# A change to a kernel

A Trainium2 kernel in raw Bass. Each change is traced through the code before it is run; then its result is given, and at the end why.

## The inputs

From the reference program:

~~~python
D_MODEL = 1024
BATCH = 1
SEQ = 256
DEPTH = 2
CHUNK = 64
N_A_LAYERS = DEPTH // 2
N_B_LAYERS = DEPTH - N_A_LAYERS
SSM_EXPAND = 2
D_INNER = SSM_EXPAND * D_MODEL
SSM_HEAD_DIM = 64
SSM_HEADS = D_INNER // SSM_HEAD_DIM
SSM_GROUPS = 8
SSM_HEADS_PER_GROUP = SSM_HEADS // SSM_GROUPS
D_STATE = 128
D_CONV = 4
CONV_DIM = D_INNER + 2 * SSM_GROUPS * D_STATE
D_IN_PROJ = 2 * D_INNER + 2 * SSM_GROUPS * D_STATE + SSM_HEADS
DT_MIN = 1e-3
DT_MAX = 1e-1
SB_HEADS = 16
SB_HEAD_DIM = D_MODEL // SB_HEADS
SB_WIDTH = SB_HEADS * SB_HEAD_DIM
Q_BLOCK = 128
D_FF = 4 * D_MODEL
DEEPNORM_ALPHA = (2 * DEPTH) ** 0.25
DEEPNORM_BETA = (8 * DEPTH) ** -0.25
LN_EPS = 1e-5
RMS_EPS = 1e-5
DEPTH_2 = 1
H_A = 8
HD_A = 64
W_A = H_A * HD_A
MOBA_BLOCK = 256
MOBA_TOPK = 3
Q_CHUNK = 64
NUM_BUCKETS = 32
MAX_EXACT = NUM_BUCKETS // 2
MAX_DISTANCE = 128
H_B = 4
HD_B = 128
W_B = H_B * HD_B
CONV_K = 4
DN_CHUNK = 64
N_GROUPS = 4
EXPERTS_PER_GROUP = 8
TOPK_IN_GROUP = 2
D_FF_EXPERT = 256
def setup_inputs(seed=0):
    out = dict(first_inputs(seed))
    for name, value in second_inputs(seed + 1).items():
        if name != "x":
            out[name + "_2"] = value
    return out
def setup_inputs(seed=0):
    import zlib
    import numpy as np
    out = dict(_drawn_inputs(seed))
    spreads = {}
    factors = {'ssm_conv_b': 3.473,
     'rel_bias_2': 3.225,
     'final_norm_w_2': 7.716,
     'norm1_w_2': 8.0,
     'norm2_w_2': 5.204,
     'b_mod_2': 3.135,
     'onorm_w_2': 8.0,
     'b_rg_2': 8.0,
     'b_re_2': 45.626}
    for name, (base, spread) in spreads.items():
        noise = np.random.default_rng([zlib.crc32(name.encode()), seed]).standard_normal(out[name].shape)
        drawn = base * np.exp(spread * noise) if base else spread * noise
        out[name] = jnp.asarray(drawn.astype(out[name].dtype))
    for name, factor in factors.items():
        out[name] = (out[name] * factor).astype(out[name].dtype)
    return out
~~~

## The kernel

This version passes the check below. Parts that the changes do not touch are left out, as marked.

~~~python
from contextlib import ExitStack
import concourse.bass as bass
from concourse import mybir
F32 = mybir.dt.float32
F32R = mybir.dt.float32r
ACT = mybir.ActivationFunctionType
ALU = mybir.AluOpType
AX_X = mybir.AxisListType.X
P = 128
T = 256
TT = T // P
D = 1024
KD = D // P
ALPHA = 4.0 ** 0.25
LN_EPS = 1e-5
RMS_EPS = 1e-5
EPS2 = 1e-6
NEG = -1e30
D_INNER = 2048
XT_TILES = D_INNER // P
GROUPS = 8
PAIRS = 16
CHUNKS = 16
SB_PAIRS = 8
EXPERTS = 32
H_A = 8
H_B = 4
UNIT = 2048
RING = 6
AHEAD = 4
COUNTS = [("in", 24), ("out", 8), ("mod0", 4), ("mlp0", 32), ("mod1", 4), ("k", 4), ("q", 4), ("v", 4), ("o", 4),
          ("mod2", 4), ("mlp1", 32), ("mod3", 4), ("qa", 2), ("ka", 2), ("va", 2), ("conv2", 6), ("zb", 2), ("gate", 8),
          ("mod4", 4), ("up_a", 2), ("up_b", 2), ("wout2", 4), ("mod5", 4), ("moe", 96)]
FIRST = {}
_n = 0
for _name, _count in COUNTS:
    FIRST[_name] = _n
    _n += _count
UNITS = _n
CONST = {}
_n = 0
for _name, _count in [("ident", 128), ("anti", 128), ("triu_ones", 256), ("mask_neg", 256), ("later", 128),
                      ("before", 128), ("rank", 8)]:
    CONST[_name] = (_n, _n + _count)
    _n += _count
CONST_W = _n
COLS = {}
_n = 0
for _name, _count in [("conv_w", 128), ("conv_b", 32), ("skip", 16), ("norm_w", 16), ("conv2_w", 48), ("c", 8)]:
    COLS[_name] = (_n, _n + _count)
    _n += _count
COLS_W = _n
ROWS = {}
_n = 0
for _name, _count in [("dt_bias", 32), ("a_log", 32), ("a_log2", 4), ("dt_bias2", 4), ("onorm", 128),
                      ("b_route", 36)]:
    ROWS[_name] = (_n, _n + _count)
    _n += _count
# ... lines 59 to 65 stand in the diff
    _down = 24 * ((_e - 1) // 8) + (3 * _n + 1 if _n else 23)
    MOE_ORDER += ([24 * _g + max(3 * _n - 1, 0), 24 * _g + max(3 * _n, 1)] if _e < 32 else []) + [_down]
COUNT = dict(COUNTS)
MLP_ORDER = [0, 1, 3, 2]
for _e in range(3, 16):
    MLP_ORDER += [2 * _e - 1, 2 * _e - 2]
MLP_ORDER += [30, 31]
STAGE = {"vkq": [("v", 0), ("v", 1), ("v", 2), ("k", 0), ("q", 0), ("v", 3)] + [(n, k) for k in range(1, 4) for n in ("k", "q")],
         "o": [("o", n) for n in (0, 2, 1, 3)],
         "moe": [("moe", n) for n in MOE_ORDER], "mlp0": [("mlp0", n) for n in MLP_ORDER],
         "mlp1": [("mlp1", n) for n in MLP_ORDER]}
STAGES_IN_ORDER = ("in", "out", "mlp0", "vkq", "o", "mlp1", "va", "zb", "qa", "ka", "conv2", "gate", "up_a", "up_b",
                   "wout2", "moe")
ORDER = [u for name in STAGES_IN_ORDER
         for u in (STAGE[name] if name in STAGE else [(name, n) for n in range(COUNT[name])])]
UNITS = len(ORDER)
PLACE = {u: p for p, u in enumerate(ORDER)}
def at(name, n=0):
    return PLACE[name, n]
def gate_up_at(e, half):
    g, n = divmod(e, 8)
    return at("moe", 24 * g + (half if n == 0 else 3 * n - 1 + half))
def down_at(e):
    g, n = divmod(e, 8)
    return at("moe", 24 * g + (3 * n + 4 if n < 7 else 23))
def gated_by(e, nt):
    return 2 + nt * e if e >= 0 else 0
CONV_HALVES = (1, 1, 2, 1, 1, 2, 1, 1)
CONV_IN_HEAD = {1: 1, 2: 2, 4: 3, 5: 4, 7: 5}
def up_at(m, e):
    return at(f"mlp{m}", max(2 * e - 1, 0))
def mlp_down_at(m, e):
    return at(f"mlp{m}", 2 * e + 2 if e < CHUNKS - 1 else 31)
def kq_at(i):
    return at(("k", "q")[i % 2], i // 2)
O_BANKS = ((5, 1), (0, 3))
DENSE = (4, 3)
def wait(eng, sem, value):
    if isinstance(value, int) and value <= 0:
        return
    eng.wait_ge(sem, value)
class Steps:
    def __init__(self, eng, sem):
        self.eng, self.sem, self.n = eng, sem, 0
    def __call__(self, instruction):
        self.n += 1
        instruction.then_inc(self.sem, 1)
        self.eng.wait_ge(self.sem, self.n)
def build(nc, x, weights, small, consts, levels, onehot, cols, rows, ln_rows, rms_rows, b_mod, rel_bias, out):
    with ExitStack() as ctx:
        def mem(name, kib, shape, dt=F32):
            return nc.alloc_sbuf_tensor_at(name, shape, dt, offset=16512 + int(kib * 1024))
        def sem(name):
            return ctx.enter_context(nc.semaphore(name))
        ctx.enter_context(nc.sbuf_tensor("arena", [P, 212800 // 4], F32))
        PS = ctx.enter_context(nc.psum_tensor("banks", [P, 8, 512], F32))
        table_dram = nc.dram_tensor("bias_table", (H_A, TABLE_W), F32)
        h_dram = nc.dram_tensor("h_rows", (T, D), F32)
        raw = [mem(f"raw{j}", 16 * j, [P, UNIT]) for j in range(RING)]
        lo = [mem(f"w_lo{j}", 16 * j, [P, UNIT], F32R) for j in range(RING)]
        hi = [mem(f"w_hi{j}", 16 * j + 8, [P, UNIT], F32R) for j in range(RING)]
        h = mem("h", 96, [P, TT, D])
        hTh = mem("hT_hi", 104, [P, KD, T], F32R)
        hTl = mem("hT_lo", 112, [P, KD, T], F32R)
        const = mem("const", 120, [P, CONST_W])
        col = mem("col", 124.25, [P, COLS_W])
        row = mem("row", 125.25, [P, ROWS_W])
        tiny = mem("tiny", 126.25, [P, 384])
        ln_row = mem("ln_gain_bias", 128, [P, 2, D])
        ident = const[:, slice(*CONST["ident"])]
        anti = const[:, slice(*CONST["anti"])]
        triu_ones = const[:, slice(*CONST["triu_ones"])]
        triu, ones = triu_ones[:, 0:128], triu_ones[:, 128:256]
        mask_neg = const[:, slice(*CONST["mask_neg"])]
        later = const[:, slice(*CONST["later"])]
        before = const[:, slice(*CONST["before"])]
        rank = const[:, slice(*CONST["rank"])]
        cc = {n: col[:, a:b] for n, (a, b) in COLS.items()}
        rr = {n: row[:, a:b] for n, (a, b) in ROWS.items()}
        stats = tiny[:, 0:24].rearrange("p (t c s) -> p t c s", t=2, c=2)
# ... lines 146 to 257 left out
        S = Signals()
        raw_ready = [S[f"raw_ready{j}"] for j in range(RING)]
        def bank(n, m=1):
# ... lines 261 to 282 left out
        def _(act):
# ... lines 284 to 290 left out
            def tr_high(r, n, bank):
                act.wait_ge(S["tr_done"], 4 * r + n + 1)
                A(hTh[:, 4 * (n % 2):4 * (n % 2) + 4, n // 2 * P:(n // 2 + 1) * P], tr_bank(n, bank), ACT.Copy
                  ).then_inc(S["tr_hi"], 1)
# ... lines 295 to 599 left out
            def group_high(g, half, bank=7):
                act.wait_ge(S["tr_done"], 28 + 2 * g + half + 1)
                A(hgh[g % 2][:, 4 * half:4 * half + 4, :], tr_bank(0, bank), ACT.Copy).then_inc(S["tr_hi"], 1)
# ... lines 603 to 642 left out
            with act.If(crowd <= CROWD):
# ... lines 644 to 650 left out
        def _(pe):
# ... lines 652 to 1129 left out
            pe.wait_ge(S["yb_lo"], 2)
            pe.wait_ge(S["gate_read"], 8)
            last_two(lambda n, t: tile_N(at("up_b", n), t, tiles(ybTh, ybTl), 0, 4,
                                         [[PS[:, 4 + 2 * n + b, :] for b in range(TT)]], True, True))
            def wout2_tile(n, t):
                pe.wait_ge(S["tr_lo"], 20 + 2 * t + n % 2 + 1)
                return tile_N(at("wout2", n), t, hT, 4 * (n % 2), 4, [[PS[:, 2 * (n // 2) + c, :] for c in range(TT)]],
                              n % 2 == 0, n % 2 == 1)
            to_T_tile(5, 0, mm_a, 20, 0)
            wout2_tile(0, 0)
            wout2_tile(1, 0)
            to_T_tile(5, 1, mm_a, 20, 0)
            wout2_tile(2, 0)
            wout2_tile(3, 0).then_inc(S["tile_done"], 1)
            for n in range(2):
                wout2_tile(n, 1).then_inc(S["unit_done"], 1)
            to_T_tile(6, 0, hn, 24, 0)
            for n in range(2, 4):
                wout2_tile(n, 1).then_inc(S["unit_done"], 1)
            def logits(t):
                pe.wait_ge(S["tr_lo"], 24 + 2 * t + 2)
                return small_tile(PS[:, 0, 64 * t:64 * t + 36], t, 40, 36)
            def dense(half, t):
                return tile_N(gate_up_at(0, half), t, hT, 4 * half, 4, [[PS[:, b, :] for b in DENSE]], half == 0,
                              half == 1)
            logits(0)
            dense(0, 0)
            to_T_tile(6, 1, hn, 24, 0)
            dense(1, 0)
            logits(1).then_inc(S["small_mm"], 1)
            dense(0, 1).then_inc(S["unit_done"], 1)
            dense(1, 1).then_inc(S["unit_done"], 1)
            pe.wait_ge(S["rt_done"], 1)
            oh = route[:, 0, :, 0:4]
            mm(PS[:, 2, 0:4], before, oh[:, 0, :], start=True, stop=True)
            mm(PS[:, 2, 4:8], ones, oh[:, 0, :], start=True, stop=False)
            mm(PS[:, 2, 4:8], before, oh[:, 1, :], start=False, stop=True)
            mm(PS[:, 2, 8:12], ones, oh[:, 0, :], start=True, stop=False)
            mm(PS[:, 2, 8:12], ones, oh[:, 1, :], start=False, stop=True).then_inc(S["small_mm"], 1)
            def gather_half(g, half, bank=7):
                for c in range(4):
                    for t in range(TT):
                        d = (4 * half + c) * P
                        last = mm(tr_bank(0, bank)[:, c, :], hn[:, t, d:d + P], gather[:, g, t, :],
                                  start=t == 0, stop=t == 1)
                last.then_inc(S["tr_done"], 1)
            pe.wait_ge(S["gather_ready"], 1)
            gather_half(0, 0)
            gather_half(0, 1, 0)
            def moe(nt):
                outs = [[PS[:, 3 + (c if nt == 1 else 2 * c + t), :] for t in range(nt)] for c in range(2)]
                def gate_up(e, half):
                    g = e // 8 % 2
                    unit_N(gate_up_at(e, half), tiles(hgh[g], hgl[g]) if nt == 1 else hT, 4 * half, 4,
                           [[PS[:, e % 2 if nt == 1 else t, :] for t in range(nt)]], half == 0, half == 1, nt)
                def transposes(e):
                    pe.wait_ge(S["gu_done"], gated_by(e, nt))
                    if e:
                        pe.wait_ge(S["act_lo"], 32 + e)
                    if nt == 1 and e == 0:
                        for c in range(2):
                            for t in range(TT):
                                last = mm(PS[:, 2, c * P:(c + 1) * P], ubuf[0][:, 256 * t + c * P:256 * t + (c + 1) * P],
                                          gather[:, 0, t, :], start=t == 0, stop=t == 1)
                        last.then_inc(S["e_tr"], 1)
                        return
                    for t in range(nt):
                        for c in range(2):
                            last = pe.transpose(PS[:, 2, (nt * c + t) * P:(nt * c + t + 1) * P],
                                                ubuf[e % 2][:, 256 * t + c * P:256 * t + (c + 1) * P], ident)
                    last.then_inc(S["e_tr"], 1)
                def down(e, start, stop):
                    pe.wait_ge(S["act_lo"], 32 + e + 1)
                    unit_N(down_at(e), tiles(eTh[e % 2], eTl[e % 2]), 0, 2, outs, start, stop, nt)
                def scatter_half(g, t):
                    wait(pe, S["sc_read"], 2 * g + t)
                    for c in range(2):
                        pe.wait_ge(S["yg_lo"], 2 * g + c + 1)
                        for n, part in enumerate((ygh, ygl)):
                            last = mm(PS[:, 5 + c, :], scatter[:, g, t * P:(t + 1) * P],
# ... lines 1210 to 1215 stand in the diff
                        for t in range(TT):
                            last = mm(PS[:, 2, 8 * g:8 * g + 8], gather[:, g, t, :], comb[:, t, 8 * g:8 * g + 8],
                                      start=t == 0, stop=t == 1)
                    last.then_inc(S["small_mm"], 1)
                    for g in range(4):
                        for t in range(TT):
                            o = (g % 2) * T + t * P
                            last = pe.transpose(PS[:, 5 + g // 2, o:o + P], gather[:, g, t, :], ident)
                        if g % 2:
                            last.then_inc(S["sct_mm"], 1)
                    pe.wait_ge(S["sct_sb"], 2)
                    pe.wait_ge(S["slot_read"], 1)
                for e in range(EXPERTS + 1):
                    g, n = divmod(e, 8)
                    if nt == 1 and n == 0 and g < 4:
                        pe.wait_ge(S["tr_lo"], 28 + 2 * g + 2)
                    if 1 <= e < EXPERTS:
                        wait(pe, S["gu_done"], gated_by(e - 2 if nt == 1 else e - 1, nt))
                        gate_up(e, 0)
                    if e >= 1:
                        transposes(e - 1)
                    if 1 <= e < EXPERTS:
                        gate_up(e, 1)
                    if nt == 1 and g and n in (3, 5):
                        scatter_half(g - 1, n // 2 - 1)
                    if nt == 1 and g < 3 and n in (4, 6):
                        pe.wait_ge(S["tr_lo"], 28 + 2 * (g + 1) + n // 2 - 2)
                        gather_half(g + 1, n // 2 - 2)
                    if e >= 1:
                        before_g, last_n = divmod(e - 1, 8)
                        if nt == 1 and last_n == 0:
                            wait(pe, S["yg_sb"], 2 * before_g)
                        down(e - 1, last_n == 0 if nt == 1 else e == 1, last_n == 7 if nt == 1 else e == EXPERTS)
                if nt == 1:
                    for t in range(TT):
                        scatter_half(3, t)
            pe.wait_ge(S["small_read"], 6 + 1)
            crowd = pe.value_load(most[0:1, 0:1], min_val=0, max_val=T)
            with pe.If(crowd <= CROWD):
                moe(1)
            with pe.Else():
                moe(2)
        @block.vector
        def _(dve):
            tt, ts, stt = dve.tensor_tensor, dve.tensor_scalar, dve.scalar_tensor_tensor
            step = Steps(dve, S["dve_step"])
            def split(u):
                if u >= UNITS:
                    return
                dve.wait_ge(S["w_hi_done"], u + 1)
                tt(lo[u % RING][:, :], raw[u % RING][:, :], hi[u % RING][:, :].bitcast(F32), ALU.subtract
                   ).then_inc(S["w_lo_done"], 1)
            def tr_low(r, n, bank):
                dve.wait_ge(S["tr_hi"], 4 * r + n + 1)
                a = (slice(None), slice(4 * (n % 2), 4 * (n % 2) + 4), slice(n // 2 * P, (n // 2 + 1) * P))
                tt(hTl[a], tr_bank(n, bank), hTh[a].bitcast(F32), ALU.subtract).then_inc(S["tr_lo"], 1)
            def to_T(r, banks=4):
                for n in range(4):
                    tr_low(r, n, banks + n)
            def tile_low(r, t, banks):
                for n in range(2 * t, 2 * t + 2):
                    tr_low(r, n, banks + t + 2 * (n % 2))
            def softplus(out, n, s, before=0):
                dve.wait_ge(s, before + 1)
                step(ts(su[:, 0:n], st[:, 0:n], 1.0, None, ALU.add))
                step(ts(sv[:, 0:n], su[:, 0:n], -1.0, None, ALU.add))
                step(tt(sv[:, 0:n], st[:, 0:n], sv[:, 0:n], ALU.subtract))
                step(dve.reciprocal(su[:, 0:n], su[:, 0:n]))
                step(tt(sv[:, 0:n], sv[:, 0:n], su[:, 0:n], ALU.mult))
                dve.wait_ge(s, before + 2)
                step(tt(sv[:, 0:n], sv[:, 0:n], sw[:, 0:n], ALU.add))
                step(stt(out, sx[:, 0:n], 0.0, sv[:, 0:n], ALU.max, ALU.add))
            to_T(0)
            for j in range(AHEAD):
                split(j)
            dve.wait_ge(S["small_hi_done"], 2)
            tt(small_lo[:, :], small_raw[:, :], small_hi[:, :].bitcast(F32), ALU.subtract
               ).then_inc(S["small_lo_done"], 1)
            for n in range(16):
                dve.wait_ge(S["conv_first"], 2 * n + 2)
# ... lines 1296 to 1776 left out
            def moe(nt):
# ... lines 1778 to 1794 left out
                def group_low(g, half, bank=7):
                    dve.wait_ge(S["tr_hi"], 28 + 2 * g + half + 1)
# ... lines 1797 to 1857 left out
            with dve.If(crowd <= CROWD):
# ... lines 1859 to 2076 left out
~~~

## The check

Each version is built for the chip and then run in the instruction-level simulator with its race detector on. The run must end, and the outputs must be finite and agree with the reference within bounds. A version can fail by a data race, a semaphore race, a deadlock, NaN or inf, wrong values, a read of memory that it has not written, or a refusal by the build. The simulator fills memory that was never written with NaN and refuses most reads of bytes that still belong to an earlier tile.

## Change 1, to the kernel above

~~~diff
--- before.py
+++ after.py
@@ -59,7 +59,7 @@
 ROWS_W = _n
 SMALL_W = 76
 TABLE_W = 384
-CROWD = P
+CROWD = -1
 MOE_ORDER = [0, 1]
 for _e in range(1, 33):
     _g, _n = divmod(_e, 8)
@@ -1210,6 +1210,8 @@
                                       part[:, 512 * c:512 * c + 512], start=n == 0, stop=n == 1)
                     last.then_inc(S["sc_mm"], 1)
                 pe.wait_ge(S["mod_read"], 12)
+                if nt == 2:
+                    pe.wait_ge(S["tr_hi"], 28 + 2)
                 if nt == 1:
                     pe.wait_ge(S["gather_ready"], 2)
                     for g in range(4):
~~~

### Trace

1. Hunk 1 sets `CROWD` from `P` (128) to -1. Its printed uses are the branches `If(crowd <= CROWD)` on ACT, PE and DVE. Hunk 2 adds, inside PE's `moe(nt)` for nt == 2 only, a wait for `tr_hi` to reach 28 + 2 = 30. It touches no shape, offset or bank.

2. Which branch runs? PE loads `crowd` with `min_val=0, max_val=T`, so the value lies in 0..256. No such value is at most -1 in a signed compare, so `Else` and `moe(2)` run. ACT and DVE print the same condition with the same constant, so the engines pick the same side. An unsigned reading of -1 would send all three to `moe(1)`, which the unchanged kernel also contains. The Trainium skill does not say how the compare encodes a negative immediate.

3. Can `tr_hi` reach 30? ACT's `tr_high(r, n, bank)` increments once per quarter. Round 6 is the last (`to_T_tile(6, 0, hn, 24, 0)`, `to_T_tile(6, 1, ...)`), and 4*6 + 3 + 1 = 28. `group_high(0, 0)` then waits for `tr_done` 29 and gives 29. `group_high(0, 1)` waits for `tr_done` 30 and gives 30. So the value 30 names exactly group 0's two evacuations.

4. Does PE feed those two before the branch? `gather_half(0, 0)` and `gather_half(0, 1, 0)` stand ahead of `small_read` and `pe.If`, and each ends with `last.then_inc(S["tr_done"], 1)`. So `tr_done` reaches 30 in both branches, and PE's new wait does not hold back its own producers.

5. Does ACT call `group_high(0, ...)` outside its nt == 1 work? The calls are in left-out lines 603 to 642. What is printed is that `group_high` is defined at the level of the ACT block, beside `tr_high`, with `bank` as an argument to match the second gather's bank 0. DVE's `group_low` is instead nested in `moe(nt)`. That shape agrees with ACT evacuating before its branch, though the call itself is unseen. If it were only in `moe(1)`, the new wait would hang. No printed line shows that.

6. What does the wait guard? `gather_half(0, 1, 0)` wrote bank 0 and ACT reads it. For nt == 2 `gate_up(1, 0)` writes `PS[:, t, :]`, banks 0 and 1. Its other wait is `gu_done` >= `gated_by(0, 2)` = 2, which concerns expert 0's dense banks 4 and 3. The new wait precedes the loop, so ACT's bank 0 read has finished. The `tr_hi` increment is attached to the ACT copy itself, hence a completion signal.

7. Might DVE still read bank 0 for the low half? `group_low` waits on `tr_hi` and its calls are left out. hT rather than `hgh`/`hgl` feeds nt == 2, so this branch has no PE consumer for that low part. Nothing printed makes such a read occur.

8. Banks for `moe(2)`: `outs` are 3 + 2c + t, namely 3, 5 and 4, 6. Transposes use bank 2, columns (2c + t)*128, ending at 512, exactly one bank. Bank 7 stays with the first gather and is not rewritten. Bank 2 held routing counts; `small_read` >= 7 precedes the branch.

9. First trip: e = 0 does nothing. At e = 1 gate_up(1, 0) needs `gu_done` 2; transposes(0) needs 2; down(0) needs `act_lo` 33 before writing banks 3 and 4, where expert 0's dense result lay. The dense reads come before the activation, so the dependency covers the overwrite.

10. Middle trip e = 10: gate_up(10, 0) needs `gated_by(9, 2)` = 20, both tiles of expert 9. transposes(9) needs `act_lo` 41, so expert 8's transposed data has left bank 2. down(9) needs 42. Last trip e = 32: no gate_up, transposes(31) needs 64 and 63, down(31) needs 64 and has stop set. Start is only at e == 1, so one accumulation spans banks 3 to 6 without another first flag there.

11. Weights: `gate_up_at` and `down_at` do not depend on nt, so `MOE_ORDER` and the ring sequence are the same. The dense path calculates all 256 tokens for each expert, and the combination weights are zero for unselected ones, so values should agree. The combining lines on DVE are left out.

12. Weighing: no failure follows from the printed lines. The riskiest access is `gate_up(1, 0)` into bank 0, closed by `pe.wait_ge(S["tr_hi"], 28 + 2)`. The residual risk is a hang if ACT's group 0 copies are absent in the fallback, or a fault in unseen nt == 2 lines. The forecast is a pass.

Verdict before the run: it passes the check (chance of passing: 74 in 100).

### Result

The version passed the check.

## Why change 1 passed

A near version failed with a data race:

~~~text
PsumBankConflict: PSUM bank conflict (core 0): Activation READ(banks) and the earlier PE WRITE(banks) both use PSUM bank 0, partitions 0-31, and nothing orders them: the earlier instruction is PE instruction #6211 and engine Activation is only synchronized with PE instructions through #6209.
Prior Instruction I-10999 :  PE Matmult out=[dt.float32@banks_set:[[4096, 128], [1, 512]]] in=[dt.float32r@w_lo0_55_set:[[2048, 128], [1, 512]], dt.float32r@hT_hi_68_set:[[2048, 128], [1, 128]]] start_tensor_calc=False stop_tensor_calc=False tile_size=(128, 128) tile_position=(0, 0) 
[cut]
~~~

From that version to this one:

~~~diff
--- before.py
+++ after.py
@@ -1211,4 +1211,6 @@
                     last.then_inc(S["sc_mm"], 1)
                 pe.wait_ge(S["mod_read"], 12)
+                if nt == 2:
+                    pe.wait_ge(S["tr_hi"], 28 + 2)
                 if nt == 1:
                     pe.wait_ge(S["gather_ready"], 2)
~~~

The easiest place to break is bank 0 at the branch. `gather_half(0, 1, 0)` fills it before PE's `pe.If`, and in `moe(2)` `gate_up(1, 0)` writes `PS[:, t, :]`, banks 0 and 1. Its own wait, `gu_done` at `gated_by(0, 2)` = 2, concerns expert 0's dense result in banks 4 and 3, not the gather's reader. `pe.wait_ge(S["tr_hi"], 28 + 2)` orders the write after ACT's second group 0 copy: round 6 ends at 28 and the two `group_high` copies give 29 and 30.

The near version lacks only that wait. Its message names an Activation read of bank 0 against PE #6211, a matmul of `w_lo0` with `hT_hi` over 512 columns, with Activation synchronized only through #6209. That fits the low-weight product of `gate_up(1, 0)` against `group_high` half 1; the exact ACT instruction is likely, since it is not printed.

In `moe(1)`, the wait `tr_lo` >= 28 + 2 at e = 0 covers the same bank, because `group_low` itself waits on `tr_hi` up to 30.

The deciding rule is in the Trainium skill's PSUM page: two engines must not access one bank and quadrant at once. The message enforces it.

On a chip. No chip run of this version is shown, and a pass in the simulator leaves that open.

The trace in hindsight. The forecast was right. Step 6 decided it: it named bank 0, the `gate_up(1, 0)` write, the ACT copy and the new wait. Recounting gives the same 29 and 30, banks 3 to 6, and thresholds 20, 41, 42, 63 and 64. 

Step 5 rested on left-out ACT calls. The pass settles that `tr_hi` reaches 30 on the branch taken, and the near run shows an Activation read of bank 0 beside the `hT` product, so `moe(2)` was taken and step 2's doubt about -1 closes. Steps 7 and 11 leaned on unseen DVE lines; the pass shows no conflict or wrong value there in the simulator.

To carry over. When a change makes a fallback branch run, check each PSUM bank filled before the branch: the wait that protects its reader may stand only in the other branch, and then the fallback's first write to that bank needs a wait that covers that reader, in the fallback or ahead of the branch.
